# A change to a kernel

A Trainium2 kernel in raw Bass. Each change is traced through the code before it is run; then its result is given, and at the end why.

## The inputs

From the reference program:

~~~python
D_MODEL = 1024
BATCH = 1
SEQ = 512
DEPTH = 2
CHUNK = 64
N_MIXERS = 2
RET_HEADS = 4
RET_DK = D_MODEL // RET_HEADS
RET_DV = 2 * RET_DK
RET_QK = RET_HEADS * RET_DK
RET_VW = RET_HEADS * RET_DV
ROPE_BASE = 10000.0
ATT_HEADS = 16
ATT_DH = D_MODEL // ATT_HEADS
PAST_CHUNKS = 8
BAND_PAST = PAST_CHUNKS * CHUNK
BAND = (PAST_CHUNKS + 1) * CHUNK
MAX_REL = 256
REL_TABLE = MAX_REL + CHUNK
D_FF = 4 * D_MODEL
EPS = 1e-6
DEPTH_2 = 1
HEAD_DIM = 64
A_HEADS = 4
B_HEADS = 4
C_HEADS = 8
C_KV_HEADS = 2
A_W = A_HEADS * HEAD_DIM
B_W = B_HEADS * HEAD_DIM
C_QW = C_HEADS * HEAD_DIM
C_KVW = C_KV_HEADS * HEAD_DIM
N_BRANCH = 3
IN_SIZES = (A_W, A_W, A_W, B_W, B_W, B_W, B_HEADS, C_QW, C_KVW, C_KVW, D_MODEL, D_MODEL, D_MODEL)
IN_COLS = sum(IN_SIZES)
MOBA_BLOCK = 256
MOBA_TOPK = 3
Q_BLOCK = 128
WINDOW = 128
NUM_BUCKETS = 32
MAX_DISTANCE = 4096
D_FF_2 = 2816
CONV_WIDTH = 3
NEG = -1e30
SCALE = HEAD_DIM ** -0.5
_drawn_inputs = setup_inputs
def setup_inputs(seed=0):
    out = dict(first_inputs(seed))
    for name, value in second_inputs(seed + 1).items():
        if name != "x":
            out[name + "_2"] = value
    return out
def setup_inputs(seed=0):
    import zlib
    import numpy as np
    out = dict(_drawn_inputs(seed))
    spreads = {}
    factors = {'ret_gn_g': 4.621,
     'att_rel_bias': 23.024,
     'b_f_2': 22.136,
     'sinks_2': 7.701,
     'conv_b_2': 4.025,
     'mlp_norm_g': 4.037,
     'ln1_2': 3.106,
     'ln2_2': 3.851}
    for name, (base, spread) in spreads.items():
        noise = np.random.default_rng([zlib.crc32(name.encode()), seed]).standard_normal(out[name].shape)
        drawn = base * np.exp(spread * noise) if base else spread * noise
        out[name] = __import__('jax').numpy.asarray(drawn.astype(out[name].dtype))
    for name, factor in factors.items():
        out[name] = (out[name] * factor).astype(out[name].dtype)
    return out
~~~

## The kernel

This version passes the check below. Parts that the changes do not touch are left out, as marked.

~~~python
from contextlib import ExitStack
import numpy as np
import concourse.bass as bass
from concourse import mybir
F32 = mybir.dt.float32
F32R = mybir.dt.float32r
ALU = mybir.AluOpType
ACT = mybir.ActivationFunctionType
P = 128
S = 512
D = 1024
KT = D // P
TT = S // P
# ... lines 14 to 19 left out
RH, RK, RV, CH = 4, 256, 512, 64
# ... lines 21 to 23 left out
HEAD, WINDOW = 64, 128
FF2 = 2816
PAIRS = FF2 // P
GROUPS = [6, 6, 6, 4]
SCALE = HEAD ** -0.5
# ... lines 29 to 34 left out
C_CW = C_GN + RH * RV // P
C_CB = C_CW + 3 * 2 * PAIRS
# ... lines 37 to 44 left out
N_UNITS = U_RET + U_MLP + U_ATT + U_MLP + U_HEADS + U_MERGE + U_WO + U_GLU
P_AT, P_W = [0, 128, 384, 768], [128, 256, 384, 512]
# ... lines 47 to 56 stand in the diff
    def __init__(self, b, a=0, i=None):
        self.b, self.a, self.i = b, a, i
    def __add__(self, n):
        return Lin(self.b + n, self.a, self.i)
    def __sub__(self, n):
        return self + -n
    def __mul__(self, n):
        return Lin(self.b * n, self.a * n, self.i)
    def __floordiv__(self, n):
        assert self.a % n == 0
        return Lin(self.b // n, self.a // n, self.i)
    def __mod__(self, n):
        assert self.a % n == 0
        return self.b % n
    def val(self):
        if not self.a or self.i is None:
            return self.b
        x = self.i if self.a == 1 else self.i * self.a
        return x + self.b if self.b else x
    def fold(self, m):
        return Lin(self.b % m, self.a, self.i)
    def positive(self):
        return self.b > 0 or bool(self.a)
def lin(x):
    return x if isinstance(x, Lin) else Lin(x)
def holder(sem):
    k = [0]
    def hold(eng, *waits):
        counts = [lin(count).val() for _, count in waits]
        counts = [c if isinstance(c, int) else eng.to_reg(c) for c in counts]
        if any(not isinstance(c, int) for c in counts):
            k[0] = k[0] % 16 + 1
            eng.wait_ge(sem, k[0])
        for (of, count), c in zip(waits, counts):
            assert lin(count).b > 0 or not lin(count).a
            if lin(count).positive():
                eng.wait_ge(of, c)
# ... lines 94 to 105 left out
    def step(self, pe=1, t=1):
        self.u, self.pe, self.t = self.u + 1, self.pe + pe, self.t + t
def wait(eng, sem, count):
    count = lin(count)
    assert count.b > 0 or not count.a, count.b
    if count.positive():
        eng.wait_ge(sem, count.val())
def build(nc, stream, x_t, cols, wf, f_bias, sinks, rel_pad, rel_2, c_rope, c_decay, c_sq, c_tri, c_sel,
          c_onehot, c_masked, out):
    strips = nc.dram_tensor("bias_strips", (12, P, STRIP), F32, kind="Internal").ap()
    with ExitStack() as ctx:
        def sb(name, shape, dt=F32):
            return ctx.enter_context(nc.sbuf_tensor(name, shape, dt))
        def sem(name):
            return ctx.enter_context(nc.semaphore(name))
        raw = sb("raw", [P, RING, UNIT])
        h = sb("h", [P, KT, S])
        rbc = sb("rbc", [P, S])
# ... lines 124 to 126 left out
        arena = sb("arena", [P, 17 * S])
# ... lines 128 to 142 left out
        banks = [ctx.enter_context(nc.psum_tensor(f"bank{n}", [P, S], F32)) for n in range(8)]
        def f_at(tile, n=1):
            return arena[:, tile * S:(tile + n) * S]
        def r_at(tile, n=1):
            return arena_r[:, tile * S:(tile + n) * S]
        def f32(ap):
            return ap.bitcast(F32)
# ... lines 150 to 152 left out
        ms, sd, rcol = small[:, 0, 0:4], small[:, 1, 0:4], small[:, 2, 0:4]
# ... lines 154 to 182 left out
        products_done = sem("products_done")
        tile_read = sem("tile_read")
# ... lines 185 to 231 left out
        class Heads:
            def __init__(self, n):
                self.scores = sem(f"{n}_scores")
# ... lines 235 to 238 left out
                self.probs = sem(f"{n}_probs")
                self.turned = sem(f"{n}_turned")
# ... lines 241 to 246 stand in the diff
                self.bias = [sem(f"{n}_bias0"), sem(f"{n}_bias1")]
        att = Heads("att")
        hyb = Heads("hyb")
        att_v = sem("att_v")
# ... lines 251 to 256 stand in the diff
        wf_h = sem("wf_h")
        wf_l = sem("wf_l")
# ... lines 259 to 309 left out
        af = [f_at(5), f_at(6)]
        bias = [f_at(7), f_at(8)]
        vf = arena[:, 9 * S:17 * S].rearrange("p (a t d) -> p a t d", a=8, t=TT)
        of = [f_at(9 + n) for n in range(KT)]
        sq2 = [f_at(9 + n) for n in range(4)]
        acc2 = f_at(13)
        def pair_tile(pair, a=0, b=P):
            if not pair.a:
                return arena[a:b, (9 + pair.b) * S:(10 + pair.b) * S]
# ... lines 319 to 334 stand in the diff
        ol = [r_at(8 + n) for n in range(KT)]
        gf = [f_at(n) for n in range(3)]
# ... lines 337 to 339 left out
        mg_h = [r_at(16 + n) for n in range(KT)]
        mg_l = [r_at(24 + n) for n in range(5)] + [r_at(n) for n in range(3)]
# ... lines 342 to 348 left out
        def _(sp):
# ... lines 350 to 367 left out
        def _(pe):
            at = Place()
            def mm3(dst, left, right, start, stop, check=True):
                (lh, ll), (rh, rl) = left, right
                kw = {} if check else {"skip_group_check": True}
                pe.matmul(dst, lh, rh, start=start, stop=False, **kw)
                pe.matmul(dst, lh, rl, start=False, stop=False, **kw)
                return pe.matmul(dst, ll, rh, start=False, stop=stop, **kw)
# ... lines 376 to 504 left out
            def mlp(q, n, base):
# ... lines 506 to 509 left out
                with pe.Fori(0, 3) as i:
                    at.enter(i, 16, 16, 16)
                    proj(us, first=[(u_lo, Lin(base, 8, i))])
                    for _ in range(7):
                        proj(us)
                    for _ in range(8):
                        proj()
                    at.leave(3)
                proj(us, first=[(u_lo, base + 24)])
# ... lines 519 to 526 stand in the diff
                    places = [(2, 0), (4, 0), (2, 128), (3, 0)]
                for t, (b, o) in enumerate(places):
# ... lines 529 to 536 stand in the diff
                m.then_inc(sm.scores, 1)
# ... lines 538 to 546 stand in the diff
                        m = pe.transpose(banks[b][:, o + (t - j) * P:o + (t - j) * P + P],
                                         pf[par][:, src:src + P], ident[:, :])
                m.then_inc(sm.turned, 1)
            def weigh(sm, hd, values, kind):
# ... lines 551 to 567 stand in the diff
                    proj()
                if half is not None:
                    two_tiles(attended, (xl_ready, 24) if half == 0 else None)
# ... lines 571 to 602 stand in the diff
            def spread_first():
# ... lines 604 to 611 left out
            for k in range(KT):
                m = mm3(banks[2][0:4, :], (wf_hi[:, k, :], wf_lo[:, k, :]), (x_hi[:, k, :], x_lo[:, k, :]),
                        k == 0, k == KT - 1)
            m.then_inc(f_done, 1)
            wait(pe, tile_read, at.t)
            pe.wait_ge(h_normed, KT)
# ... lines 618 to 627 stand in the diff
                if s == 1:
                    pe.wait_ge(cum_row, 1)
                if s >= 1:
                    hd = s - 1
                    turn(hyb, Lin(hd), hd % 2, "causal" if hd < 8 else "window")
                if s in HYB_UNITS or s in GATE_STEPS:
                    proj()
                if s == -1:
                    pe.wait_ge(f_row_ready, 1)
                    for t in range(TT):
# ... lines 638 to 644 stand in the diff
                              start=True, stop=True).then_inc(cum_bc, 1)
# ... lines 646 to 658 stand in the diff
                    for t in range(TT):
                        m = pe.matmul(banks[5][0:4, t * P:S], flog[:, 4 * t:4 * t + 4], tri_sb[:, 0:S - t * P],
                                      start=(t == 0), stop=(t == TT - 1))
                    m.then_inc(cum_done, 1)
            wait(pe, tile_read, at.t)
# ... lines 664 to 667 left out
            def branches(c):
# ... lines 669 to 675 left out
                m.then_inc(products_done, 1)
# ... lines 677 to 691 left out
            def down(g):
                first_pair = sum(GROUPS[:g])
# ... lines 694 to 718 left out
        def _(act):
            hold = holder(xh_ready)
            at = Place()
            next_split_made = [False]
            def split(ahead=LEAD):
                if next_split_made[0]:
                    next_split_made[0] = False
                    return
                u = at.u + ahead
                if u.a == 0 and u.b >= N_UNITS:
                    return
                wait(act, raw_landed[u % RING], (u // RING + 1) * 16)
                wait(act, products_done, at.pe)
                act.activation(w_hi[:, u % RING, :], raw[:, u % RING, :], ACT.Copy).then_inc(hi_ready, 1)
# ... lines 733 to 858 left out
            def mlp_up(base):
                for j in range(KT):
                    split()
                    at.step()
                    wait(act, u_ready, lin(base) + (j + 1))
                    act.activation(uh[j], uf[j % 2], ACT.Copy).then_inc(u_hi, 1)
# ... lines 865 to 877 left out
            def exps(sm, hd, par, window=False):
                hold(act, (sm.negmax, hd + 1))
                for t in range(TT):
                    a, w = (CP_AT[t], CP_W[t]) if window else (P_AT[t], P_W[t])
                    act.activation(pf[par][:, a:a + w], pf[par][:, a:a + w], ACT.Exp, bias=nm[par][:, t:t + 1],
# ... lines 883 to 907 stand in the diff
                    split()
# ... lines 909 to 930 stand in the diff
                    at.step(1, 0)
                wait(act, products_done, at.pe)
                for t in range(TT):
# ... lines 934 to 952 stand in the diff
            act.wait_ge(gains_made, 1)
# ... lines 954 to 976 stand in the diff
                if s in HYB_UNITS or s in GATE_STEPS:
                    split()
                    at.step()
                if 0 <= s < 16:
                    if s >= 8:
                        par = s % 2
                        act.wait_ge(hyb.negmax, s + 1)
# ... lines 984 to 992 stand in the diff
                if s == 0:
# ... lines 994 to 996 left out
                    act.activation(cum_sb, banks[5][0:4, :], ACT.Copy, scale=-1.0).then_inc(cum_row, 1)
                if s >= 1:
# ... lines 999 to 1006 stand in the diff
            act.wait_ge(hyb.o, 16)
            def merged_hi(c):
                wait(act, merged, c + 1)
                act.activation(mg_h[c.b] if not c.a else arena_r[:, bass.ds((c * S + 16 * S).val(), S)],
                               mf_at(c), ACT.Copy).then_inc(xh_ready, 1)
            split()
            at.step(1, 0)
            for j in range(KT):
                act.activation(oh[j], of[j], ACT.Copy).then_inc(o_hi, 1)
            for c in range(2):
                split()
                at.step(1, 0)
                wait(act, tile_read, at.t)
# ... lines 1020 to 1046 left out
            def his(pair):
                tile = (pair - 1).fold(12)
                hold(act, (s_ready, pair + 1))
                act.activation(sh_all[:, bass.ds(tile.val(), 1), :].rearrange("p a n -> p (a n)"), sf[pair.b % 2],
                               ACT.Copy).then_inc(s_hi, 1)
            def glu_pair(pair, first=False):
                for n in range(2):
# ... lines 1054 to 1057 left out
                    act.activation(cy[2 * (pair.b % 2) + n], cz[2 * (pair.b % 2) + n][:, 2:S + 2], ACT.Identity,
                                   scale=col(k + (C_CW + 2 * 2 * PAIRS)), bias=col(k + C_CB)).then_inc(conv_0, 1)
# ... lines 1060 to 1085 left out
        def _(dve):
            hold = holder(xh_ready)
            at = Place()
            next_split_made = [False]
            def split(ahead=LEAD):
                if next_split_made[0]:
                    next_split_made[0] = False
                    return
                u = at.u + ahead
                if u.a == 0 and u.b >= N_UNITS:
                    return
                wait(dve, hi_ready, u + 1)
                s = u % RING
                dve.tensor_tensor(w_lo[:, s, :], raw[:, s, :], f32(w_hi[:, s, :]), ALU.subtract).then_inc(lo_ready, 1)
# ... lines 1100 to 1261 left out
            def mlp_up(base):
                for j in range(KT):
                    split()
                    at.step()
                    scaled(zf[j % 2]).then_inc(tile_read, 1)
                    wait(dve, tile_read, at.t)
                    dve.scalar_tensor_tensor(uf[j % 2], zf[j % 2], 0.0, zf[j % 2], ALU.max, ALU.mult)\
                        .then_inc(u_ready, 1)
                    wait(dve, u_hi, lin(base) + (j + 1))
                    dve.tensor_tensor(ul[j], uf[j % 2], f32(uh[j]), ALU.subtract).then_inc(u_lo, 1)
# ... lines 1272 to 1285 left out
            def maxima(sm, hd, par, n_bias, kind, sink=None):
                hold(dve, (sm.scores, hd + 1), *([n_bias] if n_bias is not None else []))
                window = kind == "window"
                places = [(2, 0), (2, 128), (3, 0), (3, 256)] if window else [(2, 0), (4, 0), (2, 128), (3, 0)]
                for t, (b, o) in enumerate(places):
# ... lines 1291 to 1297 left out
                    dve.tensor_tensor_reduce(pf[par][:, a:a + w], banks[b][:, o:o + w], bt, 1.0, LOWEST,
                                             ALU.add, ALU.max, mx[par][:, t:t + 1]).then_inc(sm.biased, 1)
                wait(dve, sm.biased, hd * 4 + 4)
                if sink is None:
                    dve.tensor_scalar(nm[par], mx[par], -1.0, None, ALU.mult).then_inc(sm.negmax, 1)
                else:
# ... lines 1304 to 1310 stand in the diff
                    dve.tensor_tensor(pt_l[:, a:a + w], banks[b][:, o:o + w], f32(pt_h[:, a:a + w]),
                                      ALU.subtract).then_inc(sm.turned_lo, 1)
# ... lines 1313 to 1375 stand in the diff
            last_tiles(5, C_BOTH, 1)
            rms(BOTH)
# ... lines 1378 to 1387 stand in the diff
                if kk == 1:
                    dve.wait_ge(first_spread, 1)
                if kk:
                    for j in range(3 * kk - 3, min(3 * kk, KT)):
                        dve.scalar_tensor_tensor(h[:, j, :], h[:, j, :], col(C_FIN + j), banks[3][:, :],
# ... lines 1393 to 1400 stand in the diff
            dve.tensor_scalar(nsink, sink_b, -1.0, None, ALU.mult).then_inc(sink_ready, 1)
            split()
            at.step()
            scaled(hc_f).then_inc(tile_read, 1)
# ... lines 1405 to 1411 stand in the diff
                    if 4 <= s < 8:
# ... lines 1413 to 1415 left out
                    maxima(hyb, Lin(s), s % 2, (hyb.bias[s % 2], BIAS_COUNT[s]) if BIAS_COUNT[s] else None, kind,
                           None if s < 8 else SINK_OF[s - 8])
                if s == 0:
                    dve.wait_ge(f_act, 1)
                    dve.tensor_scalar(fe, fe, 1.0, None, ALU.add).then_inc(f_step, 1)
# ... lines 1421 to 1426 left out
                if 0 <= s < 8:
                    inverse(hyb, Lin(s), s % 2)
                elif 8 <= s < 16:
                    dve.wait_ge(hyb.exp, 4 * s + 4)
                    dve.wait_ge(sink_exp, s - 7)
# ... lines 1432 to 1444 stand in the diff
                                      banks[6][:, 0:16].rearrange("p (t a) -> p t a", t=TT),
                                      fb_b.unsqueeze(1).broadcast_to([P, TT, 4]), ALU.add).then_inc(f_step, 1)
                    dve.wait_ge(f_step, 1)
                    dve.scalar_tensor_tensor(fn, fl, -1.0, fl, ALU.mult, ALU.min).then_inc(f_step, 1)
                if s == 0:
                    dve.wait_ge(f_act, 2)
                    dve.wait_ge(f_step, 4)
                    dve.tensor_tensor(flog, fl, fn, ALU.subtract).then_inc(f_step, 1)
            def merged_lo(c):
                wait(dve, xh_ready, c + (48 + 1))
                if c.a:
                    hi, lo = (arena_r[:, bass.ds((c * S + n * S).val(), S)] for n in (16, 24))
                else:
                    hi, lo = mg_h[c.b], mg_l[c.b]
                dve.tensor_tensor(lo, mf_at(c), f32(hi), ALU.subtract).then_inc(xl_ready, 1)
            def gates(c, between=None):
                for g, b in enumerate((0, 1, 5)):
                    split()
                    at.step(1, 0)
                    wait(dve, products_done, at.pe)
                    dve.tensor_tensor(gf[g], banks[b][:, :], rbc[:, :], ALU.mult).then_inc(gate_read, 1)
                    if between:
                        between(g)
            def branches(c, gate):
                split()
                at.step(1, 0)
                wait(dve, products_done, at.pe)
                wait(dve, merged, c)
                for g in range(3):
                    wait(dve, gate_sig, c * 3 + (g + 1))
                    dve.tensor_tensor(mt[g], banks[2 + g][:, :], gate[g], ALU.mult).then_inc(branch_read, 1)
                wait(dve, branch_read, c * 3 + 3)
                dve.tensor_tensor(mt[3], mt[0], mt[1], ALU.add).then_inc(merge_a, 1)
                wait(dve, merge_a, c + 1)
                dve.tensor_tensor(mf_at(c), mt[3], mt[2], ALU.add).then_inc(merged, 1)
            def o_los(g):
                for j in range(4 * g, min(4 * g + 4, KT)):
                    wait(dve, o_hi, j + 1)
                    dve.tensor_tensor(ol[j], of[j], f32(oh[j]), ALU.subtract).then_inc(o_lo, 1)
# ... lines 1484 to 1506 left out
            def taps(pair, n):
                par = pair.b % 2
# ... lines 1509 to 1514 left out
            def product(pair):
                par = pair.b % 2
# ... lines 1517 to 1567 left out
        def _(pool):
            hold = holder(xh_ready)
# ... lines 1570 to 1671 left out
def rope_tables():
    half = RK // 2
# ... lines 1674 to 1720 left out
    for hd in range(RH):
        for at in (hd * RK, hd * RK + P, D + hd * RK, D + hd * RK + P):
# ... lines 1723 to 1826 left out
~~~

## The check

Each version is built for the chip and then run in the instruction-level simulator with its race detector on. The run must end, and the outputs must be finite and agree with the reference within bounds. A version can fail by a data race, a semaphore race, a deadlock, NaN or inf, wrong values, a read of memory that it has not written, or a refusal by the build. The simulator fills memory that was never written with NaN and refuses most reads of bytes that still belong to an earlier tile.

## Change 1, to the kernel above

~~~diff
--- before.py
+++ after.py
@@ -47,10 +47,14 @@
 T_AT, T_W = [0, 512, 896, 1152], [512, 384, 256, 128]
 CP_AT, CP_W = [0, 128, 384, 640], [128, 256, 256, 256]
 CT_AT, CT_W = [0, 256, 512, 768], [256, 256, 256, 128]
-HYB_UNITS = {-1: (2, (1, 0)), 0: (3, (1, 1)), 1: (4, (0, 0)), 2: (5, (0, 1)), 3: (6, (1, 0)), 4: (7, (1, 1)),
-             5: (8, (0, 0)), 6: (9, (0, 1)), 7: (10, (1, 0)), 9: (11, (0, 0)), 11: (12, (1, 0))}
+TURNED = [(5, 0), (6, 0), (7, 0), (6, 384)]
+TURNED_WINDOW = [(5, 0), (5, 256), (6, 0), (6, 256)]
+HYB_UNITS = {-1: 0, 0: 1, 1: 0, 2: 1, 3: 0, 4: 1, 5: 0, 6: 1, 7: 0, 9: 0, 11: 0}
+QK_OF = [4, 4, 4, 4, 4, 2, 2, 2]
+QK_LO = [0, 4, 8, 12, 16, 20, 22, 24]
+QK_HI_OF = [6, 6, 6, 6, 6, 2, 2, 2]
+QK_HI = [0, 6, 12, 18, 24, 30, 32, 34]
 GATE_STEPS = {8: 0, 10: 1, 12: 2, 13: 3, 14: 4, 15: 5}
-HYB_TILES = [2, 4, 6, 8, 10, 11, 12, 13]
 SINK_OF = [j + 4 * half for j in range(4) for half in range(2)]
 BIAS_COUNT = [16, 16, 32, 32, None, None, None, None] + [48 + 16 * (n // 2) for n in range(8)]
 class Lin:
@@ -241,6 +245,7 @@
                 self.turned_hi = sem(f"{n}_turned_hi")
                 self.turned_lo = sem(f"{n}_turned_lo")
                 self.pv = sem(f"{n}_pv")
+                self.o_part = sem(f"{n}_o_part")
                 self.o = sem(f"{n}_o")
                 self.qk_hi = sem(f"{n}_qk_hi")
                 self.qk_lo = sem(f"{n}_qk_lo")
@@ -251,6 +256,7 @@
         bias_masked = sem("bias_masked")
         stage_hi = sem("stage_hi")
         stage_lo = sem("stage_lo")
+        zeroed = sem("zeroed")
         hyb_vh = sem("hyb_vh")
         hyb_vl = sem("hyb_vl")
         hc_turned = sem("hc_turned")
@@ -319,16 +325,20 @@
             return arena[a:b, bass.ds((pair * S + 9 * S).val(), S)]
         def mf_at(c):
             return mf[:, c.b, :] if not c.a else arena[:, bass.ds((c * S + 9 * S).val(), S)]
-        ah = [[r_at(2 * n + m) for m in range(2)] for n in range(2)]
-        al = [[r_at(4 + 2 * n + m) for m in range(2)] for n in range(2)]
+        q_st, kh_st, kl_st = [r_at(0), r_at(1)], [r_at(2), r_at(3)], [r_at(4), r_at(5)]
         pt_h, pt_l = arena_r[:, 8 * S:8 * S + 1280], arena_r[:, 8 * S + 1280:8 * S + 2560]
-        vs_h, vs_l = r_at(13), r_at(14)
+        vs = r_at(13, 2).rearrange("p (t n) -> p t n", t=TT)
         ao_h = [r_at(15 + n) for n in range(KT)]
-        ao_l = [r_at(23 + n) for n in range(6)] + [r_at(n) for n in range(2)]
-        hv_h = [r_at(13 + n) for n in range(4)]
-        hv_l = [r_at(17 + n) for n in range(4)]
+        ao_l = [r_at(23 + n) for n in range(6)] + [r_at(6 + n) for n in range(2)]
+        hv = [r_at(13 + 2 * n, 2).rearrange("p (a n) -> p a n", a=4) for n in range(TT)]
         hc_f = f_at(6)
-        hc_h, hc_l = r_at(21), r_at(22)
+        hc = r_at(21, 2).rearrange("p (a n) -> p a n", a=4)
+        def two_heads(ap):
+            return ap.rearrange("p (a d) -> p a d", d=HEAD)
+        def value_hi(tile):
+            return tile.rearrange("p a (h k d) -> p (a h) k d", h=2, k=2)[:, :, 0, :]
+        def value_lo(tile):
+            return tile.rearrange("p a (h k d) -> p (a h) k d", h=2, k=2)[:, :, 1, :]
         f_row = arena[0:4, 13 * S:14 * S]
         tri_sb, cum_sb, sel_sb = f_at(16), arena[0:4, 15 * S:16 * S], arena[0:4, 14 * S:15 * S]
         oh = [r_at(n) for n in range(KT)]
@@ -519,8 +529,7 @@
                 for _ in range(7):
                     proj(us)
             mlp(1, 1, 0)
-            def scores(sm, hd, q, k, half, kind):
-                lo, hi = HEAD * half, HEAD * half + HEAD
+            def scores(sm, hd, half, kind):
                 if kind == "window":
                     places = [(2, 0), (2, 128), (3, 0), (3, 256)]
                 else:
@@ -529,8 +538,10 @@
                     w = (CP_W if kind == "window" else P_W)[t]
                     k0 = (t + 1) * P - w
                     dst = banks[b][:, o:o + w]
-                    m = mm3(dst, (q[0][lo:hi, t * P:t * P + P], q[1][lo:hi, t * P:t * P + P]),
-                        (k[0][lo:hi, k0:k0 + w], k[1][lo:hi, k0:k0 + w]), True, kind != "key", False)
+                    q = q_st[half][:, t * P:t * P + P]
+                    pe.matmul(dst, q, kh_st[half][:, k0:k0 + w], start=True, stop=False, skip_group_check=True)
+                    m = pe.matmul(dst, q, kl_st[half][:, k0:k0 + w], start=False, stop=kind != "key",
+                                  skip_group_check=True)
                     if kind == "key":
                         m = pe.matmul(dst[:, w - P:w], sqr[:, 0, :], sqr[:, 2, :],
                                       start=False, stop=True, skip_group_check=True)
@@ -538,9 +549,11 @@
             def turn(sm, hd, par, kind):
                 window = kind == "window"
                 wait(pe, sm.probs, hd * 4 + 4)
-                wait(pe, sm.o, hd)
-                places = [(5, 0), (5, 256), (6, 0), (6, 256)] if window else [(5, 0), (6, 0), (7, 0), (6, 384)]
-                for j, (b, o) in enumerate(places):
+                places = TURNED_WINDOW if window else TURNED
+                for j in (0, 1, 3, 2):
+                    b, o = places[j]
+                    if b == 7:
+                        wait(pe, sm.o, hd)
                     for t in range(j, min(j + 2, TT) if window else TT):
                         k0 = 0 if not window else (t + 1) * P - CP_W[t]
                         src = (CP_AT if window else P_AT)[t] + j * P - k0
@@ -551,17 +564,20 @@
                 window = kind == "window"
                 ta, tw = (CT_AT, CT_W) if window else (T_AT, T_W)
                 wait(pe, sm.turned_lo, hd * 4 + 4)
+                wait(pe, sm.o, hd)
                 for j in range(TT):
-                    m = mm3(banks[7][:, j * P:j * P + tw[j]], values(j),
-                            (pt_h[:, ta[j]:ta[j] + tw[j]], pt_l[:, ta[j]:ta[j] + tw[j]]),
-                            j == 0, j == TT - 1, False)
+                    dst = banks[7][:, j * P:j * P + tw[j]]
+                    pe.matmul(dst, values(j), pt_h[:, ta[j]:ta[j] + tw[j]], start=j == 0, stop=False,
+                              skip_group_check=True)
+                    m = pe.matmul(dst, values(j), pt_l[:, ta[j]:ta[j] + tw[j]], start=False, stop=j == TT - 1,
+                                  skip_group_check=True)
                 m.then_inc(sm.pv, 1)
-            def staged(j):
-                return vs_h[:, j * P:j * P + P], vs_l[:, j * P:j * P + P]
+            def staged(half):
+                return lambda j: vs[:, j, half * P:half * P + P]
             def attended(k):
                 return ao_h[k], ao_l[k]
             def att_step(s, par, unit=True, late=True, early=True, half=None):
-                head_par, pair_par = par
+                head_par = par
                 if late:
                     turn(att, s - 1, head_par, "chunk")
                 if unit:
@@ -571,32 +587,32 @@
                 if late:
                     if head_par == 0:
                         wait(pe, stage_lo, (s + 1) // 2)
-                    weigh(att, s - 1, staged, "chunk")
+                    weigh(att, s - 1, staged(head_par), "chunk")
                 if early:
-                    wait(pe, att.qk_lo, s + (3 - head_par))
+                    wait(pe, att.qk_lo, s * 2 + 4)
                     wait(pe, att.biased, (s + 1) * 4)
                     if s.b == -1:
                         pe.wait_ge(masks_ready, 1)
                         pe.wait_ge(squares_landed, 16)
                         pe.wait_ge(att_v, 8)
-                    k_of = (ah[pair_par][1], al[pair_par][1])
-                    scores(att, s + 1, (ah[pair_par][0], al[pair_par][0]), k_of, head_par, "chunk")
+                        pe.wait_ge(zeroed, 2)
+                    scores(att, s + 1, head_par, "chunk")
             proj(first=[(xl_ready, 16)], hooks={7: lambda: mean_square(2)})
             proj(hooks={4: lambda: spread_rms(2)})
             for c in range(2):
                 for kk in range(4):
                     token_major(kk, banks_read=(att_v, 0) if c and kk == 0 else None)
-            att_step(Lin(-1), (0, 0), late=False)
-            att_step(Lin(0), (1, 0), late=False)
+            att_step(Lin(-1), 0, late=False)
+            att_step(Lin(0), 1, late=False)
             for j in range(4):
-                att_step(Lin(1 + j), (j % 2, (1 + j // 2) % 2))
+                att_step(Lin(1 + j), j % 2)
             with pe.Fori(0, 2) as i:
                 at.enter(i, 4, 4, 4)
                 for j in range(4):
-                    att_step(Lin(5 + j, 4, i), (j % 2, (1 + j // 2) % 2))
+                    att_step(Lin(5 + j, 4, i), j % 2)
                 at.leave(2)
             for s in range(13, 17):
-                att_step(Lin(s), ((s + 1) % 2, (s + 1) // 2 % 2), unit=False, early=s < 15, half=s - 13)
+                att_step(Lin(s), (s + 1) % 2, unit=False, early=s < 15, half=s - 13)
             for n in range(4):
                 two_tiles(lambda k: attended(4 + k), (xl_ready, 28) if n == 0 else None)
             mlp(4, 3, 32)
@@ -618,10 +634,10 @@
             for t in range(TT):
                 m = pe.transpose(banks[3][:, t * P:t * P + P], hc_f[:, t * P:t * P + P], ident[:, :])
             m.then_inc(hc_turned, 1)
-            def hyb_values(p):
+            def hyb_values(p, half):
                 if p < 4:
-                    return lambda j: (hv_h[j][:, p * P:p * P + P], hv_l[j][:, p * P:p * P + P])
-                return lambda j: (hc_h[:, j * P:j * P + P], hc_l[:, j * P:j * P + P])
+                    return lambda j: hv[j][:, p, half * P:half * P + P]
+                return lambda j: hc[:, j, half * P:half * P + P]
             for s in range(-1, 17):
                 if 4 <= s < 8:
                     pe.wait_ge(cum_bias, s - 3)
@@ -638,7 +654,7 @@
                         m = pe.transpose(banks[6][:, 4 * t:4 * t + 4], f_row[:, t * P:t * P + P], ident[0:4, 0:4])
                     m.then_inc(f_done, 1)
                 if s >= 1:
-                    weigh(hyb, Lin(hd), hyb_values(hd // 2), "causal" if hd < 8 else "window")
+                    weigh(hyb, Lin(hd), hyb_values(hd // 2, hd % 2), "causal" if hd < 8 else "window")
                 if 4 <= s + 1 < 8:
                     wait(pe, hyb.turned_lo, 4 * s)
                     pe.matmul(banks[5][:, :], sel_sb[:, (s - 3) * P:(s - 2) * P], cum_sb[:, :],
@@ -646,13 +662,12 @@
                 if s < 15:
                     hd = s + 1
                     p = hd // 2
-                    wait(pe, hyb.qk_lo, HYB_TILES[p])
+                    wait(pe, hyb.qk_lo, QK_LO[p] + QK_OF[p] * (hd % 2 + 1) // 2)
                     wait(pe, hyb.biased, 4 * hd)
                     if hd == 0:
                         pe.wait_ge(hyb_vl, 5)
-                    kp = p % 2 if p < 4 else 0
-                    scores(hyb, hd, (ah[p % 2][0], al[p % 2][0]), (ah[kp][1], al[kp][1]), hd % 2,
-                           "relative" if hd < 4 else "key" if hd < 8 else "window")
+                        pe.wait_ge(zeroed, 4)
+                    scores(hyb, hd, hd % 2, "relative" if hd < 4 else "key" if hd < 8 else "window")
                 if s == 0:
                     pe.wait_ge(f_step, 5)
                     pe.wait_ge(tri_landed, 32)
@@ -883,25 +898,32 @@
                                    accum_out=sums[par][:, t:t + 1]).then_inc(sm.exp, 1)
             def turned_his(sm, hd, window=False):
                 wait(act, sm.turned, hd + 1)
-                places = [(5, 0), (5, 256), (6, 0), (6, 256)] if window else [(5, 0), (6, 0), (7, 0), (6, 384)]
+                places = TURNED_WINDOW if window else TURNED
                 for j, (b, o) in enumerate(places):
                     a, w = (CT_AT[j], CT_W[j]) if window else (T_AT[j], T_W[j])
                     act.activation(pt_h[:, a:a + w], banks[b][:, o:o + w], ACT.Copy).then_inc(sm.turned_hi, 1)
-            def qk_hi(sm, dst):
-                wait(act, tile_read, at.t)
-                act.activation(dst, af[0], ACT.Copy).then_inc(sm.qk_hi, 1)
+            def q_hi(sm, half):
+                a = HEAD * half
+                act.activation(q_st[half][a:a + HEAD, :], af[0][a:a + HEAD, :], ACT.Copy).then_inc(sm.qk_hi, 1)
+            def k_hi(sm, half):
+                a = HEAD * half
+                for b in (HEAD - a, a):
+                    act.activation(kh_st[half][b:b + HEAD, :], af[1][a:a + HEAD, :], ACT.Copy).then_inc(sm.qk_hi, 1)
+            def o_part(sm, dst, half):
+                lo = HEAD * half
+                act.activation(dst, banks[7][HEAD - lo:2 * HEAD - lo, :], ACT.Copy).then_inc(sm.o_part, 1)
             def out_hi(pair):
                 hold(act, (att.o, pair * 2 + 2))
                 act.activation(ao_h[pair.b] if not pair.a else arena_r[:, bass.ds((pair * S + 15 * S).val(), S)],
                                pair_tile(pair), ACT.Copy).then_inc(xh_ready, 1)
-            def att_step(s, head_par, pair_par, unit_dst=None, late=True, early=True, pair=None, half=False,
-                         ended=None):
+            def att_step(s, head_par, unit=False, late=True, early=True, pair=None, half=False, ended=None,
+                         sets=True):
                 if late:
                     if head_par == 0:
                         hold(act, (att.pv, s - 1))
-                        act.activation(vs_h, pair_tile(pair), ACT.Copy).then_inc(stage_hi, 1)
+                        act.activation(value_hi(vs), two_heads(pair_tile(pair)), ACT.Copy).then_inc(stage_hi, 1)
                     turned_his(att, s - 1)
-                if unit_dst is not None:
+                if unit:
                     split()
                     at.step()
                 if half:
@@ -909,22 +931,26 @@
                     at.step(2, 2)
                 if early:
                     exps(att, s, 1 - head_par)
-                if unit_dst is not None:
-                    qk_hi(att, unit_dst)
+                if sets:
+                    if head_par:
+                        wait(act, tile_read, at.t)
+                    q_hi(att, 1 - head_par)
+                    k_hi(att, 1 - head_par)
                 if ended is not None:
                     out_hi(ended)
                 if late:
                     lo = HEAD * head_par
                     hold(act, (att.pv, s))
-                    act.activation(pair_tile(pair, lo, lo + HEAD), banks[7][lo:lo + HEAD, :], ACT.Copy).then_inc(att.o, 1)
+                    o_part(att, pair_tile(pair, lo, lo + HEAD), head_par)
             root(2)
             keep_rms(2)
-            split()
-            at.step()
-            qk_hi(att, ah[0][0])
-            split()
-            at.step()
-            qk_hi(att, ah[0][1])
+            for _ in range(2):
+                split()
+                at.step()
+            wait(act, tile_read, at.t)
+            for n in range(2):
+                q_hi(att, n)
+                k_hi(att, n)
             for c in range(2):
                 for kk in range(4):
                     split()
@@ -934,19 +960,19 @@
                     act.activation(vf[:, 4 * c:4 * c + 4, t, :],
                                    banks[4 + t][:, :].rearrange("p (a d) -> p a d", a=4), ACT.Copy,
                                    scale=rcol[:, t:t + 1]).then_inc(att_v, 1)
-            att_step(Lin(-1), 0, 0, ah[1][0], late=False, early=False)
-            att_step(Lin(0), 1, 0, ah[1][1], late=False)
+            att_step(Lin(-1), 0, True, late=False, early=False, sets=False)
+            att_step(Lin(0), 1, True, late=False)
             for j in range(4):
-                att_step(Lin(1 + j), j % 2, None, ah[(j // 2) % 2][j % 2], pair=Lin(j // 2))
+                att_step(Lin(1 + j), j % 2, True, pair=Lin(j // 2))
             with act.Fori(0, 2) as i:
                 at.enter(i, 4, 4, 4)
                 for j in range(4):
-                    att_step(Lin(5 + j, 4, i), j % 2, None, ah[(j // 2) % 2][j % 2], pair=Lin(2 + j // 2, 2, i),
+                    att_step(Lin(5 + j, 4, i), j % 2, True, pair=Lin(2 + j // 2, 2, i),
                              ended=Lin(j // 2, 2, i) if j % 2 else None)
                 at.leave(2)
             for s in range(13, 17):
-                att_step(Lin(s), (s + 1) % 2, None, late=True, early=s < 16, pair=Lin((s - 1) // 2), half=True,
-                         ended=Lin(s - 9) if s < 16 else None)
+                att_step(Lin(s), (s + 1) % 2, early=s < 16, pair=Lin((s - 1) // 2), half=True,
+                         ended=Lin(s - 9) if s < 16 else None, sets=s == 13)
             out_hi(Lin(7))
             last_tiles(4, 3, C_MLP1, 2)
             mlp(3, 32)
@@ -954,23 +980,25 @@
             last_tiles(5, BOTH, C_BOTH, 1)
             root(BOTH)
             keep_rms(BOTH)
-            split()
-            at.step()
-            qk_hi(hyb, ah[0][0])
-            split()
-            at.step()
-            qk_hi(hyb, ah[0][1])
+            for _ in range(2):
+                split()
+                at.step()
+            wait(act, tile_read, at.t)
+            for n in range(2):
+                q_hi(hyb, n)
+                k_hi(hyb, n)
             for kk in range(4):
                 split()
                 at.step(1, 0)
             wait(act, products_done, at.pe)
             for t in range(TT):
-                act.activation(hv_h[t], banks[4 + t][:, :], ACT.Copy, scale=rcol[:, t:t + 1]).then_inc(hyb_vh, 1)
+                act.activation(value_hi(hv[t]), two_heads(banks[4 + t][:, :]), ACT.Copy, scale=rcol[:, t:t + 1])\
+                    .then_inc(hyb_vh, 1)
             act.activation(wf_hi[:, :, :], wf_raw[:, :, :], ACT.Copy).then_inc(wf_h, 1)
             split()
             at.step()
             act.wait_ge(hc_turned, 1)
-            act.activation(hc_h, banks[3][:, :], ACT.Copy).then_inc(hyb_vh, 1)
+            act.activation(value_hi(hc), two_heads(banks[3][:, :]), ACT.Copy).then_inc(hyb_vh, 1)
             for s in range(-1, 17):
                 if s >= 1:
                     turned_his(hyb, Lin(s - 1), s - 1 >= 8)
@@ -984,9 +1012,12 @@
                         act.activation(es[par], nm[par], ACT.Exp, bias=sink_b[:, SINK_OF[s - 8]:SINK_OF[s - 8] + 1])\
                             .then_inc(sink_exp, 1)
                     exps(hyb, Lin(s), s % 2, s >= 8)
-                if s in HYB_UNITS:
-                    n, dst = HYB_UNITS[s]
-                    qk_hi(hyb, ah[dst[0]][dst[1]])
+                if 0 <= s < 14:
+                    if not s % 2:
+                        wait(act, tile_read, at.t if s in HYB_UNITS else at.t - 1)
+                    q_hi(hyb, s % 2)
+                    if s < 8:
+                        k_hi(hyb, s % 2)
                 if s == -1:
                     act.wait_ge(f_step, 2)
                     act.activation(fe, fn, ACT.Exp).then_inc(f_act, 1)
@@ -999,8 +1030,7 @@
                     hd = s - 1
                     lo = HEAD * (hd % 2)
                     act.wait_ge(hyb.pv, s)
-                    act.activation(of[hd // 2][lo:lo + HEAD, :], banks[7][lo:lo + HEAD, :], ACT.Copy)\
-                        .then_inc(hyb.o, 1)
+                    o_part(hyb, of[hd // 2][lo:lo + HEAD, :], hd % 2)
                 if 4 <= s + 1 < 8:
                     act.wait_ge(cum_bc, s + 1 - 3)
                     act.activation(bias[(s + 1) % 2], banks[5][:, :], ACT.Copy).then_inc(cum_bias, 1)
@@ -1304,7 +1334,7 @@
                     dve.tensor_scalar(nm[par], mx[par], -1.0, nsink[:, sink:sink + 1], ALU.mult, ALU.min)\
                         .then_inc(sm.negmax, 1)
             def turned_los(sm, hd, window=False):
-                places = [(5, 0), (5, 256), (6, 0), (6, 256)] if window else [(5, 0), (6, 0), (7, 0), (6, 384)]
+                places = TURNED_WINDOW if window else TURNED
                 for j, (b, o) in enumerate(places):
                     a, w = (CT_AT[j], CT_W[j]) if window else (T_AT[j], T_W[j])
                     wait(dve, sm.turned_hi, hd * 4 + ((2, 2, 4, 4) if window else (1, 4, 4, 4))[j])
@@ -1313,63 +1343,97 @@
             def inverse(sm, hd, par):
                 wait(dve, sm.exp, hd * 4 + 4)
                 dve.reciprocal(rinv[par], sums[par]).then_inc(sm.rinv, 1)
-            def qk_tile(sm, n, scale, dst):
-                wait(dve, sm.qk_lo, n)
+            def qk_tile(sm, n, split_before):
+                wait(dve, sm.qk_lo, split_before)
                 wait(dve, products_done, at.pe)
-                dve.scalar_tensor_tensor(af[0], banks[(at.t - 1) % 2][:, :], scale, rbc[:, :], ALU.mult, ALU.mult)\
-                    .then_inc(tile_read, 1)
-                wait(dve, sm.qk_hi, lin(n) + 1)
-                dve.tensor_tensor(dst[1], af[0], f32(dst[0]), ALU.subtract).then_inc(sm.qk_lo, 1)
+                dve.scalar_tensor_tensor(af[n], banks[(at.t - 1) % 2][:, :], (SCALE, 1.0)[n], rbc[:, :],
+                                         ALU.mult, ALU.mult).then_inc(tile_read, 1)
+            def q_lo(sm, half, hi_before):
+                a, b = HEAD * half, HEAD - HEAD * half
+                wait(dve, sm.qk_hi, hi_before + 1)
+                dve.tensor_tensor(q_st[half][b:b + HEAD, :], af[0][a:a + HEAD, :], f32(q_st[half][a:a + HEAD, :]),
+                                  ALU.subtract).then_inc(sm.qk_lo, 1)
+            def k_lo(sm, half, hi_before):
+                a = HEAD * half
+                wait(dve, sm.qk_hi, hi_before + 3)
+                dve.tensor_tensor(kl_st[half][a:a + HEAD, :], af[1][a:a + HEAD, :], f32(kh_st[half][a:a + HEAD, :]),
+                                  ALU.subtract).then_inc(sm.qk_lo, 1)
+            def zero_rows(n):
+                wait(dve, products_done, at.pe)
+                dve.memset(f32(kl_st[0])[HEAD:P, :], 0.0).then_inc(zeroed, 1)
+                dve.memset(f32(kl_st[1])[0:HEAD, :], 0.0).then_inc(zeroed, 1)
+            def o_sum(sm, dst, half):
+                lo = HEAD * half
+                dve.tensor_tensor(dst, banks[7][lo:lo + HEAD, :], dst, ALU.add).then_inc(sm.o, 1)
             def out_lo(pair):
                 wait(dve, xh_ready, pair + (24 + 1))
                 hi, lo = (ao_h[pair.b], ao_l[pair.b]) if not pair.a else (
                     arena_r[:, bass.ds((pair * S + n * S).val(), S)] for n in (15, 23))
                 dve.tensor_tensor(lo, pair_tile(pair), f32(hi), ALU.subtract).then_inc(xl_ready, 1)
-            def att_step(s, head_par, unit=None, late=True, early=True, pair=None, half=None, ended=None):
+            def att_step(s, head_par, unit=False, late=True, early=True, pair=None, half=None, ended=None,
+                         sets=True):
                 if early:
                     hd = s
                     maxima(att, hd, 1 - head_par, (bias_masked, hd + 1), "rel")
                 if late:
                     if head_par == 0:
                         wait(dve, stage_hi, (s + 1) // 2)
-                        dve.tensor_tensor(vs_l, pair_tile(pair), f32(vs_h), ALU.subtract).then_inc(stage_lo, 1)
+                        dve.tensor_tensor(value_lo(vs), two_heads(pair_tile(pair)), f32(value_hi(vs)),
+                                          ALU.subtract).then_inc(stage_lo, 1)
                     turned_los(att, s - 1)
-                if unit is not None or half is not None:
+                if unit or half is not None:
                     split()
                 if early:
                     inverse(att, s, 1 - head_par)
+                if sets and not head_par:
+                    q_lo(att, 1, s * 3 + 6)
+                    k_lo(att, 1, s * 3 + 6)
                 if half is not None:
                     at.u = at.u + 1
                     for c in range(2):
                         at.pe, at.t = at.pe + 1, at.t + 1
                         add_tile(2 * half + c)
-                if unit is not None:
+                if unit:
                     at.step()
-                    qk_tile(att, s + 3, SCALE if unit[1] == 0 else 1.0, (ah[unit[0]][unit[1]], al[unit[0]][unit[1]]))
+                    qk_tile(att, head_par, s * 2 + (6 - 2 * head_par))
+                if sets and head_par:
+                    q_lo(att, 0, s * 3 + 6)
+                    k_lo(att, 0, s * 3 + 6)
                 if ended is not None:
                     out_lo(ended)
+                if late:
+                    lo = HEAD * head_par
+                    hold(dve, (att.o_part, s))
+                    o_sum(att, pair_tile(pair, lo, lo + HEAD), head_par)
+            def first_pair(sm, n):
+                for k in range(2):
+                    split()
+                    at.step()
+                    qk_tile(sm, k, 0)
+                    if k == 0:
+                        zero_rows(n)
+                for half in range(2):
+                    q_lo(sm, half, 3 * half)
+                    k_lo(sm, half, 3 * half)
             rms(2)
             dve.wait_ge(rbc_ready, 3)
-            for n in range(2):
-                split()
-                at.step()
-                qk_tile(att, n, (SCALE, 1.0)[n], (ah[0][n], al[0][n]))
+            first_pair(att, 0)
             for _ in range(8):
                 split()
                 at.step(1, 0)
-            att_step(Lin(-1), 0, (1, 0), late=False, early=False)
-            att_step(Lin(0), 1, (1, 1), late=False)
+            att_step(Lin(-1), 0, True, late=False, early=False, sets=False)
+            att_step(Lin(0), 1, True, late=False)
             for j in range(4):
-                att_step(Lin(1 + j), j % 2, ((j // 2) % 2, j % 2), pair=Lin(j // 2))
+                att_step(Lin(1 + j), j % 2, True, pair=Lin(j // 2))
             with dve.Fori(0, 2) as i:
                 at.enter(i, 4, 4, 4)
                 for j in range(4):
-                    att_step(Lin(5 + j, 4, i), j % 2, ((j // 2) % 2, j % 2), pair=Lin(2 + j // 2, 2, i),
+                    att_step(Lin(5 + j, 4, i), j % 2, True, pair=Lin(2 + j // 2, 2, i),
                              ended=Lin(j // 2, 2, i) if j % 2 else None)
                 at.leave(2)
             for s in range(13, 17):
-                att_step(Lin(s), (s + 1) % 2, None, early=s < 16, pair=Lin((s - 1) // 2), half=s - 13,
-                         ended=Lin(s - 9) if s < 16 else None)
+                att_step(Lin(s), (s + 1) % 2, early=s < 16, pair=Lin((s - 1) // 2), half=s - 13,
+                         ended=Lin(s - 9) if s < 16 else None, sets=s == 13)
             out_lo(Lin(7))
             last_tiles(4, C_MLP1, 2)
             mlp(3, 32)
@@ -1378,10 +1442,7 @@
             dve.wait_ge(rbc_ready, BOTH + 1)
             dve.wait_ge(r_first_ready, 1)
             make_diag(r_first).then_inc(first_diag, 1)
-            for n in range(2):
-                split()
-                at.step()
-                qk_tile(hyb, n, (SCALE, 1.0)[n], (ah[0][n], al[0][n]))
+            first_pair(hyb, 1)
             for kk in range(4):
                 split()
                 at.step(1, 0)
@@ -1393,8 +1454,8 @@
                                                  ALU.mult, ALU.mult).then_inc(h_normed, 1)
             for t in range(TT):
                 wait(dve, hyb_vh, t + 1)
-                dve.scalar_tensor_tensor(hv_l[t], banks[4 + t][:, :], rcol[:, t:t + 1], f32(hv_h[t]),
-                                         ALU.mult, ALU.subtract).then_inc(hyb_vl, 1)
+                dve.scalar_tensor_tensor(value_lo(hv[t]), two_heads(banks[4 + t][:, :]), rcol[:, t:t + 1],
+                                         f32(value_hi(hv[t])), ALU.mult, ALU.subtract).then_inc(hyb_vl, 1)
             dve.wait_ge(wf_h, 1)
             dve.tensor_tensor(wf_lo[:, :, :], wf_raw[:, :, :], f32(wf_hi[:, :, :]), ALU.subtract).then_inc(wf_l, 1)
             dve.wait_ge(small_in, 48)
@@ -1405,7 +1466,8 @@
             dve.wait_ge(f_done, 1)
             dve.tensor_tensor(f_row, banks[2][0:4, :], rbc[0:4, :], ALU.mult).then_inc(f_row_ready, 1)
             dve.wait_ge(hyb_vh, 5)
-            dve.tensor_tensor(hc_l, banks[3][:, :], f32(hc_h), ALU.subtract).then_inc(hyb_vl, 1)
+            dve.tensor_tensor(value_lo(hc), two_heads(banks[3][:, :]), f32(value_hi(hc)), ALU.subtract)\
+                .then_inc(hyb_vl, 1)
             for s in range(-1, 17):
                 if 0 <= s < 16:
                     kind = "rel" if s < 4 else "key" if s < 8 else "window"
@@ -1432,13 +1494,25 @@
                     dve.tensor_tensor(sums2[s % 2], sums[s % 2], es[s % 2], ALU.add).then_inc(sink_sum, 1)
                     dve.wait_ge(sink_sum, s - 7)
                     dve.reciprocal(rinv[s % 2], sums2[s % 2]).then_inc(hyb.rinv, 1)
+                p = s // 2 + 1
+                if 0 <= s < 14 and s % 2:
+                    q_lo(hyb, 1, QK_HI[p] + QK_HI_OF[p] // 2)
+                    if p < 5:
+                        k_lo(hyb, 1, QK_HI[p] + QK_HI_OF[p] // 2)
                 if s in HYB_UNITS:
-                    n, (a, b) = HYB_UNITS[s]
                     at.step()
-                    qk_tile(hyb, n, SCALE if b == 0 else 1.0, (ah[a][b], al[a][b]))
+                    qk_tile(hyb, HYB_UNITS[s], QK_LO[(s + 3) // 2])
+                if 0 <= s < 14 and not s % 2:
+                    q_lo(hyb, 0, QK_HI[p])
+                    if p < 5:
+                        k_lo(hyb, 0, QK_HI[p])
                 if s in GATE_STEPS:
                     at.step()
                     scaled(gate_0[GATE_STEPS[s]]).then_inc(tile_read, 1)
+                if s >= 1:
+                    lo = HEAD * ((s - 1) % 2)
+                    dve.wait_ge(hyb.o_part, s)
+                    o_sum(hyb, of[(s - 1) // 2][lo:lo + HEAD, :], (s - 1) % 2)
                 if s == -1:
                     dve.wait_ge(f_done, 2)
                     dve.tensor_tensor(fl.rearrange("p (t a) -> p t a", t=TT),
~~~

### Trace

1. Diff in order.
- Tables: `TURNED`, `TURNED_WINDOW`, `HYB_UNITS` reduced to a q/k index, `QK_*` counts.
- Semaphores: `o_part`, `zeroed`.
- Arena: `q_st` r0-1, `kh_st` r2-3, `kl_st` r4-5, the last two `ao_l` moved to r6-7, `vs` r13-14, `hv` r13-20, `hc` r21-22, each holding hi and lo values side by side.
- PE: `scores` and `weigh` use two matmuls, `turn` waits on `sm.o` only for bank 7, and waits are renumbered.
- ACT: `q_hi`, `k_hi` and `o_part`.
- DVE: `qk_tile` into `af[0]` or `af[1]`, `q_lo`, `k_lo`, `zero_rows`, `o_sum`, `first_pair`.

2. Score algebra. `q_st[0]` has q_hi on rows 0-63 and q_lo on 64-127 (`b = HEAD - HEAD*half`); half 1 is mirrored. `kh_st[half]` gets k_hi on both row groups from `for b in (HEAD - a, a)`. `kl_st[half]` has k_lo on q_hi's rows, and `zero_rows` fills rows 64-127 of tile 0 and 0-63 of tile 1. The two products give qh·kh + ql·kh + qh·kl, the same three terms as before. All 128 rows have a writer.

3. Value layout. `r_at(13, 2)` has 1024 columns, so `vs` is [128, 4, 256]; each 256 is (h=2, k=2, d=64). `value_hi` has shape [128, 8, 64], and a merges with h since 2*128 = 256. `two_heads` of a 512-column tile is also [128, 8, 64]. `vs[:, j, half*128:...]` is hi|lo for one head, so bank 7 receives hi·p on rows 0-63 and lo·p on 64-127. For half 0, `o_part` takes rows 64-127 into dst rows 0-63 and `o_sum` adds rows 0-63; half 1 mirrors this. For `hc`, window heads alternate kv head as `SINK_OF` does. Values agree.

4. Attention counts. Each head adds 3 to `qk_hi` and 2 to `qk_lo`. Step s prepares head s+2, so 3s+6 hi increments precede it: `s * 3 + 6`. PE scores head s+1 after `s * 2 + 4` = 2(s+2). At s=-1 that is 2, at s=0 it is 4, at s=5 it is 14, at s=14 it is 32. Setting steps are 0 to 13, giving heads 2 to 15; 16 heads give 32. In the loop the Lin coefficients become 12 and 8, with positive bases.

5. Can `af` be overwritten early? At s=1 (`head_par` 0), DVE runs `q_lo(att,1)` and `k_lo(att,1)`, then `qk_tile` waits for 2+6 = 8: four heads done. At s=2 the k tile waits for 4+4 = 8. At s=-1 and s=0 it is 4. Each `k_lo` waited for `hi_before + 3`, so ACT's reads are finished too. On even s, ACT waits for `tile_read` at the k tile; on odd s the same pair is still in place.

6. Hybrid counts. `QK_LO[p] + QK_OF[p]*(hd%2+1)//2` gives 2, 4, 6, 8, ..., 20, then 21, 22 for pair 5 and up to 26 for pair 7. `QK_HI` is 6 per pair through pair 4, then 30, 32, 34 with one per half. For s=1, the q tile waits for `QK_LO[2]` = 8; s=7 for 20; s=9 for 22; s=11 for 24. For s=8, 10, 12 the newest tile is a gate, and ACT's `at.t - 1` names the q tile before it. Keys for pairs 5 to 7 stay pair 4's, since `s < 8` and `p < 5` stop together, as the old `kp = 0` did.

7. Could ACT overwrite q or kh while PE reads? At step s it writes half s%2, last used by head s. `exps` for head s waits `negmax` s+1, whose producer waited `scores` s+1. DVE's writes to the other rows and to `kl_st` follow the new `qk_hi`. The edge holds in both sections.

8. `turn` dropped its early `sm.o` wait. Banks 5 and 6 were last read by `turned_los` of the previous head; PE's preceding `weigh` waited `turned_lo` for that head. Bank 5's gate row at s=0 is released by `cum_row`; later broadcasts by `cum_bias` at the top of steps 4 to 7. Bank 6's small transposes are released by `f_step` 5. Bank 7 in causal heads still waits `sm.o`; in window heads `turn` never touches it and `weigh` has the wait. `sm.o` now follows `o_sum`, which follows `o_part`, so both bank 7 readers are finished and never overlap. This matters for PE's next write to bank 7, because the Trainium skill's PSUM page makes two engines in one bank and quadrant an error.

9. Does ACT's partial output destroy values still needed? Its destination is the value tile. `stage_hi` and `stage_lo` read it; PE waits `stage_lo` before the even head's `weigh`, and ACT waits `att.pv`. Overwriting `vs` waits `att.pv` s-1. `out_hi` waits `att.o` pair*2+2, and `out_lo` follows `xh_ready`, so the sum is complete. At s=15, pair 6 needs 14; head 13's sum ends DVE step 14.

10. `hc_f = f_at(6)` is now also `af[1]`. Pair 0's ACT reads end before `k_lo` (wait 6), and `scaled(hc_f)` is later on DVE; the TensorE page calls that queue strict FIFO, and later splits and PE products intervene. PE's reads of `hc_f` precede the next `af[1]` write, since DVE waits `hyb_vh` 5, after `hc_turned`. Other users of tile 6 in omitted lines are not visible.

11. Zero rows: `wait(dve, products_done, at.pe)` follows the MLP's in-order matmuls, so the old u tiles are released. PE waits `zeroed` 2, then 4. Moving `ao_l` to r6-7 keeps attention's live tiles r0-5 untouched. `oh` reuses r0-7 only after `hyb.o` 16.

12. Circular waits? At hybrid s=0, DVE makes k and raises `tile_read`; ACT makes hi; DVE subtracts; then ACT reaches its f steps and DVE waits `f_act` 2. PE reaches `f_step` 5 after scores of head 1, which need `qk_lo` 4 and `hyb.biased` 4. In attention s=2: `qk_tile`, ACT hi, `q_lo`, `o_part`, `o_sum`; the next `turn` waits for `sm.probs` and, before bank 7, for that. No cycle appears. In `first_pair`, ACT splits both units before waiting for both tiles, matching DVE.

13. Operand rules. `q_lo` and `k_lo` read two SBUF inputs from the same start partition. `o_sum` has one PSUM input. ACT's row shift uses 64 rows starting at 0 or 64; the Trainium skill states no bar to differing output quadrants. The memset uses an fp32 view of zeros; how the builder treats that for float32r operands is not shown.

14. Weighing: no fault follows from the printed lines. The riskiest access is bank 7's reuse after two readers, closed by `wait(pe, sm.o, hd)` in `weigh` and before the bank 7 transpose. Residual doubt lies in omitted tile users and the memset view. The forecast is that the version passes.

Verdict before the run: it passes the check (chance of passing: 80 in 100).

### Result

The version passed the check. It also gave the right result on a Trainium2 chip.

## Why change 1 passed

A near version failed with a data race:

~~~text
RaceCondition: Single-core race (core 0)
WRITE(arena) without proper synchronization with prior op READ(arena) which is DVE instruction #537, but this WRITE is only synchronized with DVE instructions through #529.
Prior Instruction I-10467 : DVE TensorTensor wait:S[att_qk_hi]>=10 out=[dt.float32r@arena_r_set+512:[[14848, 64], [1, 512]]] in=[dt.float32@arena_set+559616:[[8704, 64], [1, 512]], dt.float32@arena_r_set+950784:[[14848, 64], [1, 512]]] op=AluOpType.subtract  update:S[att_qk_lo]++1
[cut]
~~~

From that version to this one:

~~~diff
--- before.py
+++ after.py
@@ -1396,5 +1396,5 @@
                 if unit:
                     at.step()
-                    qk_tile(att, head_par, s * 2 + (4 - 2 * head_par))
+                    qk_tile(att, head_par, s * 2 + (6 - 2 * head_par))
                 if sets and head_par:
                     q_lo(att, 0, s * 3 + 6)
~~~

The change lets both heads of a pair share `af[0]` and `af[1]`. The easiest break is a new projection overwriting an `af` tile while the same engine's subtraction still reads it. At s=1, `q_lo(att, 1, s * 3 + 6)` waits for `att_qk_hi` 10 and makes the seventh `att_qk_lo` increment; `k_lo` makes the eighth. `qk_tile` follows, and `s * 2 + (6 - 2 * head_par)` gives 8, so both reads have completed before `af[0]` is written.

The near version waits for only 6, which covers heads 0 to 2 and leaves out head 3's subtractions. Its message names that read: `wait:S[att_qk_hi]>=10`, a subtract that increments `att_qk_lo`. The input offset 559616 is 64·8704 + 5·512, which is `af[0]` from row 64. The writer is not named; it is likely the `scalar_tensor_tensor` in `qk_tile` at s=1.

The rule comes from the message: a later DVE write to bytes that an earlier DVE instruction reads needs synchronization reaching that read. Here it reached #529, short of #537. The intervening `products_done` wait did not supply it.

The trace in hindsight. Step 5 decided it: "At s=1" the q tile waits for "2+6 = 8: four heads done". Recounted: 4 from `first_pair`, 2 at s=0 and 2 at s=1, so 8 is right. Step 14 named bank 7 as riskiest, while the near version failed at the `af` reuse closed in step 5. Steps 10 and 14 left other users of tile 6 and the float32r memset view open; the build, the check and the chip accepted both. Step 10 leaned partly on the queue being strict FIFO; the message shows that queue order alone does not satisfy the checker for a write after a read.

To carry over. When a change makes two consumers share one staging tile, recount the semaphore threshold that guards its next write so that it includes the last reader's increment, even when reader and writer are both DVE instructions.
